# A change to a kernel

A Trainium2 kernel in Tile. Each change is traced through the code before it is run; then its result is given, and at the end why.

## The inputs

From the reference program:

~~~python
D_MODEL = 1024
BATCH = 1
SEQ = 128
DEPTH = 2
DEC_BATCH = 1
DEC_SEQ = 512
PAST_LEN = 128
GRID_W = 64
POS_BASE = 10000.0
EPS = 1e-6
N_MOD = 9
D_FF = 2816
N_HEADS_A = 16
HEAD_DIM_A = 64
D_INNER_A = N_HEADS_A * HEAD_DIM_A
N_GROUPS_A = 2
D_STATE = 128
CONV_A = 5
SSD_CHUNK = 128
D_XBC = D_INNER_A + 2 * N_GROUPS_A * D_STATE
POOL_WINDOWS = (2, 4, 8, 16)
N_POOL_GROUPS = len(POOL_WINDOWS)
POOL_GROUP_DIM = 128
D_POOL = N_POOL_GROUPS * POOL_GROUP_DIM
D_IN_EVEN = D_INNER_A + D_XBC + 2 * N_HEADS_A + D_POOL
D_OUT_EVEN = D_INNER_A + D_POOL
N_HEADS_C = 8
MLP_CHUNK = 128
D_C = 1024
HEAD_DIM_C = D_C // N_HEADS_C
D_D = 1024
CONV_D = 31
D_IN_ODD = 2 * D_C + 2 * D_D
D_OUT_ODD = D_C + D_D
N_EVEN = (DEPTH + 1) // 2
N_ODD = DEPTH // 2
kernel_name = 'hybrid_ssd_pool_gmlp_conformer_diffusion_step'
_first_inputs = setup_inputs
_narrow_inputs = setup_inputs
~~~

The reference program's inputs, by name, type and shape:

~~~text
x_prompt: float32 [1, 128, 1024]
x_sample: float32 [1, 512, 1024]
c: float32 [1, 1024]
state_ssd: float32 [1, 1, 2, 16, 64, 128]
c_ctx: float32 [1024]
w_mod: float32 [2, 1024, 9216]
b_mod: float32 [2, 9216]
norm_g: float32 [2, 3, 1024]
ffn_w_gate: float32 [2, 2, 1024, 2816]
ffn_w_up: float32 [2, 2, 1024, 2816]
ffn_w_down: float32 [2, 2, 2816, 1024]
ev_w_in: float32 [1, 1024, 3104]
ev_conv_w: float32 [1, 5, 1536]
ev_conv_b: float32 [1, 1536]
ev_dt_bias: float32 [1, 2, 16]
ev_a_log: float32 [1, 2, 16]
ev_d_skip: float32 [1, 16]
ev_ssd_norm_g: float32 [1, 1024]
ev_pool_w: float32 [1, 4, 128, 128]
ev_pool_scale: float32 [1, 512]
ev_w_out: float32 [1, 1536, 1024]
od_w_in: float32 [1, 1024, 4096]
od_v_ln_g: float32 [1, 1024]
od_v_ln_b: float32 [1, 1024]
od_sp_w: float32 [1, 8, 128, 128]
od_sp_b: float32 [1, 8, 128]
od_dw_w: float32 [1, 31, 1024]
od_dw_b: float32 [1, 1024]
od_cn_g: float32 [1, 1024]
od_cn_b: float32 [1, 1024]
od_w_out: float32 [1, 2048, 1024]
final_norm_g: float32 [1024]
~~~

## The kernel

This version passes the check below. Parts that the changes do not touch are left out, as marked.

~~~python
from contextlib import ExitStack
import numpy as np
import concourse.bass as bass
import concourse.bacc as bacc
import concourse.tile as tile
from concourse import mybir
from concourse.bass_utils import run_bass_kernel_spmd
F32 = mybir.dt.float32
F32R = mybir.dt.float32r
AF = mybir.ActivationFunctionType
ALU = mybir.AluOpType
PSUM = bass.MemoryType.PSUM
P = 128
D = 1024
KC = 8
T = 640
TH = 320
NP_TOK = 128
NCH = 5
DFF = 2816
NJ = 22
DEPTH = 2
NMOD = 9
NH = 16
EPS = 1e-6
WB = 9
S_UNITS = 5
DB = 8
RB = 3
PE_TAPS = 4
XW_EARLY = 150
CONV_LATE = 3000
CONV_AT = (0, 1, 4, 5, 9, 11, 14, 16)
SV_LAG = 3
LN_AT = 11
GRID_W = 64
GROUPS = ((0, 8), (8, 15), (15, 22))
POOL_WINDOWS = (2, 4, 8, 16)
CONV_A = 5
CONV_D = 31
A, B = 0, 1
SL = (slice(0, TH), slice(TH, T))
SEGS = (((0, 128, 1), (128, 320, 0)), ((320, 640, 0),))
CV = {}
_o = 0
for _n, _w in (("b_mod", 2 * 72), ("norm_g", 2 * 3 * 8), ("final_g", 8), ("ev_cw", 5 * 12), ("ev_cb", 12),
               ("ssd_g", 8), ("pool_s", 4), ("dskip", 8), ("dw_w", 31 * 8), ("dw_b", 8), ("cn_g", 8),
               ("cn_b", 8), ("vln_g", 8), ("vln_b", 8)):
    CV[_n] = _o
    _o += _w
NCV = _o
def build(tc, ap):
    nc = tc.nc
    V, S, TE, G = nc.vector, nc.scalar, nc.tensor, nc.gpsimd
    ctx = ExitStack()
    with ctx:
        ctx.enter_context(tc.manual_schedule(engines={mybir.EngineType.PE}))
        cpool = ctx.enter_context(tc.tile_pool(name="consts", bufs=1))
        wpool = ctx.enter_context(tc.tile_pool(name="weights", bufs=1))
        spool = ctx.enter_context(tc.tile_pool(name="slabs", bufs=24))
        tpool = ctx.enter_context(tc.tile_pool(name="temps", bufs=8))
        pspool = ctx.enter_context(tc.tile_pool(name="psum", bufs=8, space=PSUM))
        state = {"pool": None, "ctx": None, "raw": None}
        uid = [0]
        def nm(p):
            uid[0] += 1
            return f"{p}_{uid[0]}"
        def slab(dt=F32, where="s", cols=T):
            pool = spool if where == "s" else state["pool"]
            return pool.tile([P, cols], dt, tag="s", name=nm("slab"))
        yclose = []
        def open_phase(bufs, rb):
            state["ctx"] = ExitStack()
            state["pool"] = state["ctx"].enter_context(tc.tile_pool(name=nm("phase"), bufs=bufs, reuse_waits="tile"))
            state["raw"] = state["pool"]
            state["rb"] = rb
        def close_phase():
            if state["ctx"] is not None:
                state["ctx"].close()
                while yclose:
                    yclose.pop().close()
                state["ctx"] = None
                state["raw"] = None
        def tmp(cols=TH, dt=F32):
            return tpool.tile([P, cols], dt, tag="t", name=nm("tmp"))
        def psum(cols=512):
            return pspool.tile([P, cols], F32, tag="ps", name=nm("ps"))
        cv = cpool.tile([P, NCV], F32, name="cv")
        cst = cpool.tile([P, 3, P], F32, name="cst")
        ident, tri_le, tri_ge = cst[:, 0, :], cst[:, 1, :], cst[:, 2, :]
        ones_d = cpool.tile([P, P], F32, name="ones_d")
        ones_1 = cpool.tile([P, P], F32, name="ones_1")
        dummy = cpool.tile([P, 1], F32, name="dummy")
        eps_t = cpool.tile([P, 1], F32, name="eps_t")
        mod = cpool.tile([P, DEPTH, NMOD, KC, 2], F32, name="mod")
        G.memset(ones_d, 1.0 / D)
        G.memset(ones_1, 1.0)
        G.memset(eps_t, EPS)
        def cvc(name, i):
            o = CV[name] + i
            return cv[:, o:o + 1]
        units = {}
        plan = []
        def add_unit(key, src, n, m):
            units[key] = (src, n, m)
            plan.append(key)
        for L in range(DEPTH):
            def ffn_units(f):
                for gi, (j0, j1) in enumerate(GROUPS):
                    for j in range(j0, j1):
                        add_unit(("g", L, f, j), ap["wg"][L, f, j], 8, 128)
                        add_unit(("u", L, f, j), ap["wu"][L, f, j], 8, 128)
                    for m in range(8):
                        add_unit(("d", L, f, gi, m), ap["wd"][L, f, m, :, j0 * P:j1 * P], j1 - j0, 128)
# ... lines 115 to 139 left out
        LOOK = 2
        def load_unit(key):
            src, n, m = units[key]
            rp, rtag, rb = (wpool, "w", WB) if state["raw"] is None else (state["raw"], "raw", state["rb"])
            raw = rp.tile([P, n, m], F32, tag=rtag, name=nm("wr"), bufs=rb)
            nc.sync.dma_start(out=raw, in_=src.rearrange("p (n m) -> p n m", m=m))
            kind = key[0]
            if kind == "d" and not (key[3] == len(GROUPS) - 1 and key[4] < S_UNITS):
                pool, kw, step = state["pool"], dict(tag="wd", bufs=DB), n
            elif kind in ("d", "eoa", "ood"):
                pool, kw, step = (spool if key[-1] < S_UNITS else state["pool"]), dict(tag="s"), 4
            elif kind in ("eop", "ooc"):
                pool, kw, step = state["pool"], dict(tag="s"), 4
            else:
                pool, kw, step = wpool, dict(tag="w", bufs=WB), n
            his, los = [], []
            for k0 in range(0, n, step):
                k1 = min(n, k0 + step)
                hi = pool.tile([P, k1 - k0, m], F32R, name=nm("wh"), **kw)
                lo = pool.tile([P, k1 - k0, m], F32R, name=nm("wl"), **kw)
                S.copy(hi, raw[:, k0:k1, :])
                V.tensor_sub(lo, raw[:, k0:k1, :], hi)
                his += [hi[:, i, :] for i in range(k1 - k0)]
                los += [lo[:, i, :] for i in range(k1 - k0)]
            loaded[key] = (his, los)
        def prefetch(i):
            while wpos[0] < len(plan) and wpos[0] <= i:
                load_unit(plan[wpos[0]])
                wpos[0] += 1
        index = {k: i for i, k in enumerate(plan)}
        def W(key):
            prefetch(index[key] + LOOK)
            return loaded[key]
        mst = {}
        def open_mod():
            mst["ctx"] = ExitStack()
            mst["pool"] = mst["ctx"].enter_context(tc.tile_pool(name=nm("modw"), bufs=1, side="right",
                                                                reuse_waits="tile"))
            mst["crow"] = [mst["pool"].tile([P, D], F32, tag=f"crow{i}", name=nm("crow")) for i in range(2)]
            for i, t in enumerate(mst["crow"]):
                nc.scalar.dma_start(out=t, in_=ap["cc"][i].partition_broadcast(P))
                S.activation(out=t, in_=t, func=AF.Silu)
        def close_mod():
            mst["ctx"].close()
        def mod_items():
            for L in range(DEPTH):
                for idxs in ((0, 1), (2,), (3, 4), (5,), (6, 7), (8,)):
                    if L == 0 and idxs == (0, 1):
                        continue
                    for c in range(KC):
                        for idx in idxs:
                            yield L, idx, c
        items = mod_items()
        done = set()
        def mod_item(L, idx, c):
            w = state["raw"].tile([P, D], F32, tag="raw", name=nm("wm"), bufs=state["rb"])
            nc.sync.dma_start(out=w, in_=ap["wm"][L, idx * KC + c])
            for cond in range(2):
                junk = mst["pool"].tile([P, D], mybir.dt.bfloat16, tag="junk", name=nm("junk"), bufs=1)
                V.tensor_tensor_reduce(out=junk, in0=w, in1=mst["crow"][cond], scale=1.0,
                                       scalar=cvc("b_mod", L * 72 + idx * KC + c), op0=ALU.mult, op1=ALU.add,
                                       accum_out=mod[:, L, idx, c, cond:cond + 1])
            m = mod[:, L, idx, c, :]
            if idx in (1, 4, 7):
                V.tensor_scalar(out=m, in0=m, scalar1=1.0, scalar2=cvc("norm_g", (L * 3 + idx // 3) * 8 + c),
                                op0=ALU.add, op1=ALU.mult)
            elif idx in (2, 8):
                V.tensor_scalar(out=m, in0=m, scalar1=0.5, scalar2=None, op0=ALU.mult)
            done.add((L, idx, c))
        def pump(n):
            for _ in range(n):
                it = next(items, None)
                if it is None:
                    return
                mod_item(*it)
        def need_mod(L, idx):
            while any((L, idx, c) not in done for c in range(KC)):
                pump(1)
        def mcol(L, idx, c, cond):
            return mod[:, L, idx, c, cond:cond + 1]
        x = [slab() for _ in range(KC)]
        acc = [None, None]
        def stats(H, src):
            sq = tmp()
            S.activation(out=sq, in_=src, func=AF.Square)
            if acc[H] is None:
                acc[H] = sq
            else:
                V.tensor_add(acc[H], acc[H], sq)
        def finish(H):
            ps = psum()
            TE.matmul(ps[:, :TH], lhsT=ones_d, rhs=acc[H], start=True, stop=True)
            rs = tmp()
            S.activation(out=rs, in_=ps[:, :TH], func=AF.Sqrt, bias=eps_t)
            V.reciprocal(rs, rs)
            acc[H] = None
            return rs
        def split(src, hi, lo):
            S.copy(hi, src)
            V.tensor_sub(lo, src, hi)
        def apply_mod(H, c, rs, L, isc, ish, hnh, hnl):
            t = tmp()
            o = SL[H].start
            for (a, b, cond) in SEGS[H]:
                V.scalar_tensor_tensor(out=t[:, a - o:b - o], in0=x[c][:, a:b], scalar=mcol(L, isc, c, cond),
                                       in1=rs[:, a - o:b - o], op0=ALU.mult, op1=ALU.mult)
                S.activation(out=hnh[c][:, a:b], in_=t[:, a - o:b - o], func=AF.Identity,
                             bias=mcol(L, ish, c, cond))
                V.scalar_tensor_tensor(out=hnl[c][:, a:b], in0=t[:, a - o:b - o], scalar=mcol(L, ish, c, cond),
                                       in1=hnh[c][:, a:b], op0=ALU.add, op1=ALU.subtract)
        def mm3(ps, wh, wl, xh, xl, start, stop):
            TE.matmul(ps, lhsT=wh, rhs=xh, start=start, stop=False)
            TE.matmul(ps, lhsT=wh, rhs=xl, start=False, stop=False)
            TE.matmul(ps, lhsT=wl, rhs=xh, start=False, stop=stop)
        def run_units(H, keys, hnh, hnl, kouter=False, mid=None):
            pss = []
            ws = []
            for key in keys:
                ws.append(W(key))
                pss.append(psum())
            def one(i, k):
                wh, wl = ws[i]
                m = units[keys[i]][2]
                mm3(pss[i][:m, :TH], wh[k], wl[k], hnh[k][:, SL[H]], hnl[k][:, SL[H]], k == 0, k == 7)
            if kouter:
                for k in range(8):
                    for i in range(len(keys)):
                        one(i, k)
                    if mid and k in mid:
                        mid[k]()
            else:
                for i in range(len(keys)):
                    for k in range(8):
                        one(i, k)
            return pss
        def x_update(H, m, ps, L, gidx):
            o = SL[H].start
            for (a, b, cond) in SEGS[H]:
                V.scalar_tensor_tensor(out=x[m][:, a:b], in0=ps[:, a - o:b - o], scalar=mcol(L, gidx, m, cond),
                                       in1=x[m][:, a:b], op0=ALU.mult, op1=ALU.add)
        def out_task(H, m, key, sh, sl, L, gidx, last):
            wh, wl = W(key)
            n = len(sh)
            ps = psum()
            for k in range(n):
                mm3(ps[:, :TH], wh[k], wl[k], sh[k][:, SL[H]], sl[k][:, SL[H]], k == 0, k == n - 1)
            x_update(H, m, ps, L, gidx)
            if last:
                stats(H, x[m][:, SL[H]])
        def out_phase(keys, sh, sl, L, gidx, last, nxt=None, lag=3):
            if not last:
                for m in range(8):
                    for H in (A, B):
                        out_task(H, m, keys[m], sh, sl, L, gidx, False)
                return None
            seq = []
            for i in range(8 + lag):
                if i < 8:
                    seq.append((A, i))
                if i >= lag:
                    seq.append((B, i - lag))
            ra = None
            for (H, m) in seq:
                out_task(H, m, keys[m], sh, sl, L, gidx, True)
                if H == A and m == 5:
                    S.activation(out=dummy, in_=acc[A][:, 0:1], func=AF.Sqrt)
                if H == B and m == 8 - lag:
                    ra = finish(A)
                    if nxt:
                        nxt(A, ra, range(0, 2))
            if nxt:
                nxt(A, ra, range(2, KC))
        def boundary(first_keys, L, isc, ish, prev):
            need_mod(L, isc)
            need_mod(L, ish)
            hnh = [None] * KC
            hnl = [None] * KC
            def nxt(H, rs, cs):
                if cs[0] == 0 and H == A:
                    prefetch(index[first_keys[-1]])
                    for c in range(KC):
                        hnh[c] = slab(F32R)
                        hnl[c] = slab(F32R)
                for c in cs:
                    apply_mod(H, c, rs, L, isc, ish, hnh, hnl)
            prev(nxt)
            def mid():
                nxt(B, finish(B), range(KC))
            pa = run_units(A, first_keys, hnh, hnl, kouter=True, mid={1: mid})
            close_phase()
            return hnh, hnl, pa
        def startup(keys):
            sctx = ExitStack()
            sp = sctx.enter_context(tc.tile_pool(name="startup", bufs=1, side="right"))
            ccol = sp.tile([P, 2 * KC], F32, name="ccol")
            nc.scalar.dma_start(out=ccol, in_=ap["ccol"])
            posr = sp.tile([P, 4, 8], F32, name="posr")
            posc = sp.tile([P, 4, 64], F32, name="posc")
# ... lines 338 to 341 left out
            msel = sp.tile([P, 2], F32, name="msel")
# ... lines 343 to 346 left out
            for b in range(4):
                w = sp.tile([P, KC, 512], F32, name=f"wm0_{b}")
# ... lines 349 to 352 left out
            scol = sp.tile([P, KC, 32], F32, name="scol")
# ... lines 354 to 363 left out
            def block(b):
# ... lines 365 to 370 left out
                r = sp.tile([P, 512], F32, tag="r", name=nm("r"), bufs=2)
# ... lines 372 to 390 left out
            def main(b):
                for c in (2 * b, 2 * b + 1):
                    for H in (A, B):
                        for (wh, wl), ps in zip(ws, pss[H]):
                            mm3(ps[:, :TH], wh[c], wl[c], hnh[c][:, SL[H]], hnl[c][:, SL[H]], c == 0, c == 7)
# ... lines 396 to 409 left out
            def post(H, j, pg, pu):
                if j not in hh:
                    hh[j] = slab(F32R, "p")
                    hl[j] = slab(F32R, "p")
                sg = tmp()
                S.activation(out=sg, in_=pg[:, :TH], func=AF.Silu)
                V.tensor_mul(sg, sg, pu[:, :TH])
                split(sg, hh[j][:, SL[H]], hl[j][:, SL[H]])
# ... lines 418 to 446 left out
            def last(nxt):
                j0, j1 = GROUPS[-1]
                out_phase([("d", L, f, len(GROUPS) - 1, m) for m in range(8)], [hh[j] for j in range(j0, j1)],
                          [hl[j] for j in range(j0, j1)], L, ig, True, nxt)
            return last
        def c5(t):
            return t.rearrange("p (c t) -> p c t", t=P)
        def psum5():
            return ((psum(), 0, 3), (psum(), 3, 5))
        def ps5_at(ps, c, rows=slice(0, P)):
            t, c0, _ = ps[0] if c < 3 else ps[1]
            return t[rows, (c - c0) * P:(c - c0 + 1) * P]
        def even(prev):
# ... lines 460 to 465 left out
            def big(name, shape, dt=F32):
                return ph.tile(shape, dt, tag=name, name=nm(name), bufs=1)
            def pad_tile(n, zeros):
                t = ph.tile([P, n], F32, tag="s", name=nm("pad"))
                for a, b in zeros:
                    G.memset(t[:, a:b], 0.0)
                return t
            def fill(H, ps, pad, p0, s0):
                o = SL[H].start
                for (a, b, cond) in SEGS[H]:
                    d = a + p0 if cond == 1 else a - P + s0
                    S.copy(pad[:, d:d + b - a], ps[:, a - o:b - o])
# ... lines 478 to 481 left out
            def conv_post(H, u, ps):
# ... lines 483 to 489 left out
                ac = ph.tile([P, 642], F32, tag="s", name=nm("cacc"))
# ... lines 491 to 504 left out
            def pool_post(H, u, ps):
# ... lines 506 to 515 left out
                for step in range(g + 1):
                    nx = ph.tile([P, 664], F32, tag="s", name=nm("pl"))
# ... lines 518 to 531 left out
            def pool_mm(g):
                yph[g] = slab(F32R)
                ypl[g] = slab(F32R)
                for H in (A, B):
                    ps = psum()
                    TE.matmul(ps[:, :TH], lhsT=poolw[:, g, :], rhs=pooled[g][:, SL[H]], start=True, stop=True)
                    t = tmp()
                    S.activation(out=t, in_=ps[:, :TH], func=AF.Copy, scale=cvc("pool_s", g))
                    split(t, yph[g][:, SL[H]], ypl[g][:, SL[H]])
# ... lines 541 to 551 left out
            dtr = ph.tile([32, T], F32, tag="s", name="dtr")
# ... lines 553 to 557 left out
            def dt_post(H, ps):
                S.copy(dtr[:, SL[H]], ps[:32, :TH])
# ... lines 560 to 564 left out
                def small():
                    return tmp(NCH * 32).rearrange("p (c h) -> p c h", h=32)
# ... lines 567 to 582 left out
                def small():
                    return tmp(NCH * 32).rearrange("p (c h) -> p c h", h=32)
# ... lines 585 to 613 left out
            def b_chain(g):
                ps = psum5()
                for c in range(NCH):
                    TE.matmul(ps5_at(ps, c), lhsT=bc[g][:, c * P:(c + 1) * P], rhs=ident, start=True, stop=True)
                btok[g] = slab(F32, "p")
                for t, c0, c1 in ps:
                    S.copy(btok[g][:, c0 * P:c1 * P], t[:, :(c1 - c0) * P])
            def score_chain(g):
                ps = psum5()
                for c in range(NCH):
                    TE.matmul(ps5_at(ps, c), lhsT=bc[g][:, c * P:(c + 1) * P], rhs=bc[2 + g][:, c * P:(c + 1) * P],
                              start=True, stop=True)
                sle[g], sge[g] = slab(F32, "p"), slab(F32, "p")
                for t, c0, c1 in ps:
                    n = c1 - c0
                    for dst, tri in ((sle[g], tri_le), (sge[g], tri_ge)):
                        V.tensor_mul(c5(dst)[:, c0:c1, :], c5(t[:, :n * P]),
                                     tri[:, None, :].to_broadcast([P, n, P]))
            dt_post(A, pa[0])
            for i in range(3):
                conv_post(A, i, pa[1 + i])
            pb = run_units(B, first, hnh, hnl, kouter=True)
            dt_post(B, pb[0])
            for i in range(3):
                conv_post(B, i, pb[1 + i])
            eop = [("eop", m) for m in range(8)]
            side = {3: dt_chain, 7: cum_chain, 8: lambda: b_chain(0), 10: lambda: score_chain(0)}
            for u in range(3, 12):
                for H in (A, B):
# ... lines 643 to 646 left out
            def z_task(H, j):
                def f():
                    ps, = run_units(H, [("ei", 12 + j)], hnh, hnl)
                    if H == A:
                        z[j] = slab(F32, "p")
                    S.copy(z[j][:, SL[H]], ps[:, :TH])
                    if H == B and j % 2 == 1:
                        for i in (j - 1, j):
                            S.activation(out=z[i], in_=z[i], func=AF.Silu)
                return f
            def pool_task(H, g):
                def f():
                    ps, = run_units(H, [("ei", 20 + g)], hnh, hnl)
                    pool_post(H, 20 + g, ps)
                return f
            fillers = [z_task(H, j) for j in range(8) for H in (A, B)]
            fillers += [pool_task(H, g) for g in range(4) for H in (A, B)]
            def fill_one():
                if fillers:
                    fillers.pop(0)()
            xt, hf, hb, yps = {}, {}, {}, {}
            def tr_part(j):
                hf[j], hb[j] = slab(F32, "p"), slab(F32, "p")
                nc.sync.dma_start(out=hf[j][:, P:2 * P], in_=ap["st"][0, :, j * P:(j + 1) * P])
                nc.sync.dma_start(out=hb[j][:, 4 * P:5 * P], in_=ap["st"][1, :, j * P:(j + 1) * P])
                ps = psum5()
                for c in range(NCH):
                    TE.matmul(ps5_at(ps, c), lhsT=xs[j][:, c * P:(c + 1) * P], rhs=ident, start=True, stop=True)
                xt[j] = slab(F32, "p")
                for t, c0, c1 in ps:
                    S.copy(xt[j][:, c0 * P:c1 * P], t[:, :(c1 - c0) * P])
            xws = {}
            def xw_part(j):
                xws[j] = []
                for d in range(2):
                    xw = slab(F32, "p")
                    w = wst[:, :, 16 * d + 2 * j:16 * d + 2 * j + 2]
                    with tc.high_priority(offset=XW_EARLY):
                        V.tensor_mul(xw.rearrange("p (c h q) -> p c h q", c=NCH, h=2),
                                     xt[j].rearrange("p (c h q) -> p c h q", c=NCH, h=2),
                                     w[:, :, :, None].to_broadcast([P, NCH, 2, 64]))
                    xws[j].append(xw)
            def st_part(j):
                g = j // 4
                pst = []
                for d, cs in ((0, (0, 1, 2, 3)), (1, (0, 2, 3, 4))):
                    xw = xws[j][d]
                    p = psum()
                    for i, c in enumerate(cs):
                        TE.matmul(p[:, i * P:(i + 1) * P], lhsT=btok[g][:, c * P:(c + 1) * P],
                                  rhs=xw[:, c * P:(c + 1) * P], start=True, stop=True)
                    pst.append(p)
                fin = ph.tile([P, 2, P], F32, tag="fin", name=nm("fin"), bufs=1)
                for d in range(2):
                    S.copy(fin[:, d, :], pst[d][:, 0:P])
                nc.sync.dma_start(out=ap["ns"][:, :, j * P:(j + 1) * P].rearrange("d n q -> n d q"), in_=fin)
                for i in range(3):
                    for e in range(2):
# ... lines 705 to 715 left out
            def head_part(h):
                g = h // 8
                pf, pbk = psum5(), psum5()
                for pp, hh in ((pf, h), (pbk, 16 + h)):
                    for t, c0, c1 in pp:
                        TE.matmul(t[:, :(c1 - c0) * P], lhsT=sel[:, hh:hh + 1].to_broadcast([64, P]),
                                  rhs=rows[:, c0 * P:c1 * P], start=True, stop=True)
                E = slab(F32, "p")
                for c in range(NCH):
                    S.activation(out=c5(E)[:, c, :], in_=ps5_at(pf, c), func=AF.Identity, bias=nfb[:, c, h:h + 1])
                ctf, ctb = slab(F32, "p"), slab(F32, "p")
                for ct, pp in ((ctf, pf), (ctb, pbk)):
                    S.activation(out=ct[:, P:3 * P], in_=pp[0][0][:, P:3 * P], func=AF.Exp)
                    S.activation(out=ct[:, 3 * P:], in_=pp[1][0][:, :2 * P], func=AF.Exp)
                for c in range(NCH):
                    V.scalar_tensor_tensor(out=c5(E)[:, c, :], in0=ps5_at(pbk, c), scalar=nfb[:, c, 16 + h:17 + h],
                                           in1=c5(E)[:, c, :], op0=ALU.add, op1=ALU.min)
                S.activation(out=E, in_=E, func=AF.Exp)
                for ct in (ctf, ctb):
                    V.tensor_mul(ct[:, P:], ct[:, P:], bc[2 + g][:, P:])
                Gm = slab(F32, "p")
                for c in range(NCH):
                    S.activation(out=c5(Gm)[:, c, :], in_=c5(sge[g])[:, c, :], func=AF.Copy,
                                 scale=dt[:, c, 16 + h:17 + h])
                for c in range(NCH):
                    V.scalar_tensor_tensor(out=c5(Gm)[:, c, :], in0=c5(sle[g])[:, c, :], scalar=dt[:, c, h:h + 1],
# ... lines 742 to 744 left out
            def y_part(j):
                yp = psum5()
                for c in range(NCH):
                    for w in range(3 if c > 0 else 1):
                        for e in range(2):
                            q = slice(e * 64, e * 64 + 64)
                            Gm, ctf, ctb = heads[2 * j + e]
                            l, r = ((xt[j], Gm), (hf[j], ctf), (hb[j], ctb))[w]
                            TE.matmul(ps5_at(yp, c, q), lhsT=c5(l)[:, c, q], rhs=c5(r)[:, c, :],
                                      start=(w == 0), stop=(w == 2 or c == 0))
                for t, c0, c1 in yp:
                    sl = slice(c0 * P, c1 * P)
                    V.scalar_tensor_tensor(out=xs[j][:, sl], in0=xs[j][:, sl], scalar=cvc("dskip", j),
                                           in1=t[:, :(c1 - c0) * P], op0=ALU.mult, op1=ALU.add)
                    V.tensor_mul(z[j][:, sl], z[j][:, sl], xs[j][:, sl])
                for H in (A, B):
                    stats(H, z[j][:, SL[H]])
            tr_part(0)
            xw_part(0)
# ... lines 764 to 791 left out
            for j in range(8):
                yah.append(slab(F32R, "p"))
                yal.append(slab(F32R, "p"))
            for H in (A, B):
                for j in range(8):
                    t = tmp()
                    V.scalar_tensor_tensor(out=t, in0=z[j][:, SL[H]], scalar=cvc("ssd_g", j), in1=rs_y[H],
                                           op0=ALU.mult, op1=ALU.mult)
                    split(t, yah[j][:, SL[H]], yal[j][:, SL[H]])
            def last(nxt):
                out_phase([("eoa", m) for m in range(8)], yah, yal, 0, 5, True, nxt)
            return last
        def odd(prev):
            first = [("oga", 0), ("ogg", 0), ("oga", 1), ("ogg", 1)]
            hnh, hnl, pa = boundary(first, 1, 4, 3, prev)
            pump(1000)
            close_mod()
            open_phase(22, 2)
            ph = state["pool"]
            vctx = ExitStack()
            vp = vctx.enter_context(tc.tile_pool(name="vpool", bufs=1, side="right", reuse_waits="tile"))
            vbig = vp.tile([P, NCH, D], F32, name="vbig")
            spw = vp.tile([P, 8, P], F32, name="spw")
            spb = vp.tile([P, 8, P], F32, name="spb")
            vst = vp.tile([P, NCH, 2, 6], F32, name="vst")
            vmv = vp.tile([P, NCH, 2], F32, name="vmv")
            vrs = vp.tile([P, NCH, 1], F32, name="vrs")
            nc.scalar.dma_start(out=spw, in_=ap["spw"].rearrange("p (h t) -> p h t", t=P))
            nc.scalar.dma_start(out=spb, in_=ap["spb"][0].rearrange("(h t) -> h t", t=P).partition_broadcast(P))
            pads = {}
            co = {}
            def conv(j):
                pad = pads.pop(j)
                dg = ph.tile([P, PE_TAPS, P], F32, tag="s", name=nm("diag"))
                for i in range(PE_TAPS):
                    S.activation(out=dg[:, i, :], in_=ident, func=AF.Copy, scale=cvc("dw_w", i * 8 + j))
                ac = ph.tile([P, 655], F32, tag="s", name=nm("cacc"))
                for q0, q1 in ((0, 328), (328, 655)):
                    ps = psum()
                    for i in range(PE_TAPS):
                        TE.matmul(ps[:, :q1 - q0], lhsT=dg[:, i, :], rhs=pad[:, i + q0:i + q1],
                                  start=(i == 0), stop=(i == PE_TAPS - 1))
                    S.activation(out=ac[:, q0:q1], in_=ps[:, :q1 - q0], func=AF.Identity, bias=cvc("dw_b", j))
                with tc.high_priority(offset=-CONV_LATE):
                    for i in range(PE_TAPS, CONV_D - 1):
                        V.scalar_tensor_tensor(out=ac, in0=pad[:, i:i + 655], scalar=cvc("dw_w", i * 8 + j), in1=ac,
                                               op0=ALU.mult, op1=ALU.add)
                    co[j] = slab(F32, "p")
                    i = CONV_D - 1
                    for a, b, d in ((0, 128, 0), (128, 640, 15)):
                        V.scalar_tensor_tensor(out=co[j][:, a:b], in0=pad[:, a + d + i:b + d + i],
                                               scalar=cvc("dw_w", i * 8 + j), in1=ac[:, a + d:b + d],
                                               op0=ALU.mult, op1=ALU.add)
            def bg(slot):
                for j, at in enumerate(CONV_AT):
                    if at == slot:
                        conv(j)
            def glu_post(H, j, pga, pgg):
                if H == A:
                    t = ph.tile([P, 685], F32, tag="s", name=nm("pad"))
                    for a, b in ((0, 15), (143, 158), (670, 685)):
                        G.memset(t[:, a:b], 0.0)
                    pads[j] = t
                sg = tmp()
                S.activation(out=sg, in_=pgg[:, :TH], func=AF.Sigmoid)
                o = SL[H].start
                for (a, b, cond) in SEGS[H]:
                    d = a + 15 if cond == 1 else a + 30
                    V.tensor_mul(pads[j][:, d:d + b - a], sg[:, a - o:b - o], pga[:, a - o:b - o])
            glu_post(A, 0, pa[0], pa[1])
            glu_post(A, 1, pa[2], pa[3])
            pb = run_units(B, first, hnh, hnl, kouter=True)
            glu_post(B, 0, pb[0], pb[1])
            glu_post(B, 1, pb[2], pb[3])
            for j in range(2, 8):
                for H in (A, B):
                    pga, pgg = run_units(H, [("oga", j), ("ogg", j)], hnh, hnl)
                    glu_post(H, j, pga, pgg)
                    if H == A:
                        bg(j - 2)
            for hh in range(2):
                ps = psum()
                TE.matmul(ps[:, :512], lhsT=ones_1, rhs=spw[:, 4 * hh:4 * hh + 4, :].rearrange("p h t -> p (h t)"),
                          start=True, stop=True)
                for h in range(4 * hh, 4 * hh + 4):
                    V.scalar_tensor_tensor(out=spb[:, h, :], in0=ps[:, (h % 4) * P:(h % 4 + 1) * P],
                                           scalar=cvc("vln_b", h), in1=spb[:, h, :], op0=ALU.mult, op1=ALU.add)
            for q in range(2):
                pv = [psum() for _ in range(NCH)]
                for kp in range(4):
                    wh, wl = W(("ov", q, kp))
                    for kk in range(2):
                        k = 2 * kp + kk
                        for c in range(NCH):
                            tk = slice(c * P, (c + 1) * P)
                            TE.matmul(pv[c], lhsT=hnh[k][:, tk], rhs=wh[kk], start=(k == 0), stop=False)
                            TE.matmul(pv[c], lhsT=hnh[k][:, tk], rhs=wl[kk], start=False, stop=False)
                            TE.matmul(pv[c], lhsT=hnl[k][:, tk], rhs=wh[kk], start=False, stop=(k == 7))
                    bg(6 + 4 * q + kp)
                for c in range(NCH):
                    S.activation(out=vbig[:, c, q * 512:(q + 1) * 512], in_=pv[c], func=AF.Gelu_apprx_tanh)
                    V.bn_stats(vst[:, c, q, :], vbig[:, c, q * 512:(q + 1) * 512])
            for c in range(NCH):
                V.bn_aggr(vmv[:, c, :], vst[:, c, :, :])
            S.activation(out=vrs, in_=vmv[:, :, 1:2], func=AF.Sqrt, bias=eps_t)
            V.reciprocal(vrs, vrs)
            for c in range(NCH):
# ... lines 899 to 902 left out
            def sv(j):
                ps = psum5()
                for c in range(NCH):
                    TE.matmul(ps5_at(ps, c), lhsT=vbig[:, c, j * P:(j + 1) * P], rhs=spw[:, j, :], start=True, stop=True)
                u = yc[j]
                for t, c0, c1 in ps:
                    n = c1 - c0
                    w = tmp(n * P) if n * P <= TH else slab(F32, "p")[:, :n * P]
                    V.scalar_tensor_tensor(out=c5(w), in0=c5(t[:, :n * P]), scalar=cvc("vln_g", j),
                                           in1=spb[:, j:j + 1, :].to_broadcast([P, n, P]), op0=ALU.mult, op1=ALU.add)
                    V.tensor_mul(u[:, c0 * P:c1 * P], u[:, c0 * P:c1 * P], w)
            for j in range(8):
                for H in (A, B):
                    pu, = run_units(H, [("ou", j)], hnh, hnl)
                    if H == A:
                        yc[j] = slab(F32, "p")
                    S.activation(out=yc[j][:, SL[H]], in_=pu[:, :TH], func=AF.Gelu_apprx_tanh)
                bg(14 + j)
                if j >= SV_LAG:
                    sv(j - SV_LAG)
            for j in range(8 - SV_LAG, 8):
                sv(j)
            for j in range(8):
                ych.append(slab(F32R))
                ycl.append(slab(F32R))
                split(yc[j], ych[j], ycl[j])
            vctx.close()
            yctx = ExitStack()
            yp = yctx.enter_context(tc.tile_pool(name="ypool", bufs=10, side="right", reuse_waits="tile"))
            ydh, ydl = [], []
            for j in range(8):
                ydh.append(yp.tile([P, T], F32R, tag="s", name=nm("ydh")))
                ydl.append(slab(F32R, "p") if j >= 2 else yp.tile([P, T], F32R, tag="s", name=nm("ydl")))
            pm, pq = {}, {}
            def ln_sum(H, js):
                if js[0] == 0:
                    pm[H] = psum()
                for j in js:
                    TE.matmul(pm[H][:, :TH], lhsT=ones_d, rhs=co[j][:, SL[H]], start=(j == 0), stop=(j == 7))
            def ln_sq(H):
                pq[H] = psum()
                for j in range(8):
                    V.tensor_sub(co[j][:, SL[H]], co[j][:, SL[H]], pm[H][:, :TH])
                    sq = tmp()
                    S.activation(out=sq, in_=co[j][:, SL[H]], func=AF.Square)
                    TE.matmul(pq[H][:, :TH], lhsT=ones_d, rhs=sq, start=(j == 0), stop=(j == 7))
            def ln_out(H):
                rs = tmp()
                S.activation(out=rs, in_=pq[H][:, :TH], func=AF.Sqrt, bias=eps_t)
                V.reciprocal(rs, rs)
                for j in range(8):
                    t = tmp()
                    V.scalar_tensor_tensor(out=t, in0=co[j][:, SL[H]], scalar=cvc("cn_g", j), in1=rs,
                                           op0=ALU.mult, op1=ALU.mult)
                    S.activation(out=t, in_=t, func=AF.Silu, bias=cvc("cn_b", j))
                    split(t, ydh[j][:, SL[H]], ydl[j][:, SL[H]])
            steps = {LN_AT: lambda: (ln_sum(A, range(8)), ln_sum(B, range(8))),
                     LN_AT + 2: lambda: (ln_sq(A), ln_out(A)), LN_AT + 4: lambda: (ln_sq(B), ln_out(B))}
            for i in range(16):
                if i in steps:
                    steps[i]()
                out_task((A, B)[i % 2], i // 2, ("ooc", i // 2), ych, ycl, 1, 5, False)
            yclose.append(yctx)
            def last(nxt):
                out_phase([("ood", m) for m in range(8)], ydh, ydl, 1, 5, True, nxt)
            return last
        pv = ffn(0, 0, None)
        pv = even(pv)
        pv = ffn(0, 1, pv)
        pv = ffn(1, 0, pv)
        pv = odd(pv)
        pv = ffn(1, 1, pv)
        def final(H, rs, cs):
            for c in cs:
                t = tmp()
                V.scalar_tensor_tensor(out=t, in0=x[c][:, SL[H]], scalar=cvc("final_g", c), in1=rs,
                                       op0=ALU.mult, op1=ALU.mult)
                nc.sync.dma_start(out=ap["yT"][:, c, SL[H]], in_=t)
        pv(final)
        final(B, finish(B), range(KC))
        close_phase()
def chunk_cols(a):
    a = np.asarray(a)
    return np.ascontiguousarray(a.reshape(-1, P).T)
def constants():
    f = np.float32
    eye = np.eye(P, dtype=f)
    le = np.triu(np.ones((P, P), f))
    ge = np.tril(np.ones((P, P), f))
    cst = np.concatenate([eye, le, ge], axis=1)
    sel = np.concatenate([np.eye(32, dtype=f), np.eye(32, dtype=f)], axis=0)
    quarter = D // 4
    freqs = np.exp((f(-np.log(10000.0)) * np.arange(quarter, dtype=f) / f(quarter)).astype(f)).astype(f)
    ar = np.arange(8, dtype=f)[:, None] * freqs
    ac = np.arange(GRID_W, dtype=f)[:, None] * freqs
    rowp = np.concatenate([np.sin(ar), np.cos(ar)], axis=1).astype(f)
    colp = np.concatenate([np.sin(ac), np.cos(ac)], axis=1).astype(f)
    posr = np.ascontiguousarray(rowp.T.reshape(4, P, 8).transpose(1, 0, 2).reshape(P, 32))
    posc = np.ascontiguousarray(colp.T.reshape(4, P, GRID_W).transpose(1, 0, 2).reshape(P, 4 * GRID_W))
    pinv = np.zeros((4, T), f)
    for gi, win in enumerate(POOL_WINDOWS):
        for o, n in ((0, NP_TOK), (NP_TOK, T - NP_TOK)):
            t = np.arange(n)
            lo = np.clip(t - win // 2, 0, n)
            hi = np.clip(t - win // 2 + win, 0, n)
            pinv[gi, o:o + n] = f(1.0) / (hi - lo).astype(f)
    msel = np.zeros((P, 2), f)
    for g in range(4):
        msel[32 * g, 0] = 1.0
        msel[32 * g + 1, 1] = 1.0
    return dict(cst=cst, sel=sel, msel=msel, posr=posr, posc=posc, pinv=pinv)
def layout(i):
    i = {k: np.asarray(v) for k, v in i.items()}
    c = np.ascontiguousarray
    r = {}
    xt = np.concatenate([i["x_prompt"][0], i["x_sample"][0]], axis=0).T
    r["xT"] = c(xt.reshape(KC, P, T).transpose(1, 0, 2))
    for k, n in (("wg", "ffn_w_gate"), ("wu", "ffn_w_up")):
        r[k] = c(i[n].reshape(DEPTH, 2, KC, P, NJ, P).transpose(0, 1, 4, 3, 2, 5).reshape(DEPTH, 2, NJ, P, D))
    r["wd"] = c(i["ffn_w_down"].reshape(DEPTH, 2, NJ, P, KC, P).transpose(0, 1, 4, 3, 2, 5)
                .reshape(DEPTH, 2, KC, P, NJ * P))
    def blocks(w):
        k, m = w.shape
        return c(w.reshape(k // P, P, m // P, P).transpose(2, 1, 0, 3).reshape(m // P, P, k))
    w = i["ev_w_in"][0]
    zz, bx, bb, bd, bp = w[:, 0:1024], w[:, 1024:2048], w[:, 2048:2560], w[:, 2560:2592], w[:, 2592:3104]
    r["wei"] = blocks(np.concatenate([bb, bx, zz, bp], axis=1))
    r["wdt"] = c(bd.reshape(KC, P, 32).transpose(1, 0, 2).reshape(P, 256))
    r["weo"] = blocks(i["ev_w_out"][0])
    w = i["od_w_in"][0]
    r["woi"] = blocks(np.concatenate([w[:, 0:1024], w[:, 2048:4096]], axis=1))
    r["wov"] = c(w[:, 1024:2048].reshape(4, 2, P, 2, 512).transpose(3, 0, 2, 1, 4).reshape(2, 4, P, 1024))
    r["woo"] = blocks(i["od_w_out"][0])
    r["wm"] = c(i["w_mod"].transpose(0, 2, 1).reshape(DEPTH, 72, P, D))
    r["wm0"] = c(i["w_mod"][0, :, 0:2048].reshape(KC, P, 2, 4, 256).transpose(3, 1, 0, 2, 4).reshape(4, P, KC * 512))
    r["ccol"] = c(np.stack([i["c"][0], i["c_ctx"]], axis=1).reshape(KC, P, 2).transpose(1, 0, 2).reshape(P, 2 * KC))
    r["cc"] = c(np.stack([i["c"][0], i["c_ctx"]], axis=0))
    r["cvec"] = c(np.concatenate([
        chunk_cols(i["b_mod"]), chunk_cols(i["norm_g"]), chunk_cols(i["final_norm_g"]),
        chunk_cols(i["ev_conv_w"][0]), chunk_cols(i["ev_conv_b"][0]), chunk_cols(i["ev_ssd_norm_g"][0]),
        chunk_cols(i["ev_pool_scale"][0]), chunk_cols(np.repeat(i["ev_d_skip"][0], 64)),
        chunk_cols(i["od_dw_w"][0]), chunk_cols(i["od_dw_b"][0]), chunk_cols(i["od_cn_g"][0]),
        chunk_cols(i["od_cn_b"][0]), chunk_cols(i["od_v_ln_g"][0]), chunk_cols(i["od_v_ln_b"][0])], axis=1))
    r["hrow"] = c(np.stack([i["ev_dt_bias"][0].reshape(32), i["ev_a_log"][0].reshape(32)], axis=0)[None])
    r["poolw"] = c(i["ev_pool_w"][0].transpose(1, 0, 2).reshape(P, 512))
    r["spw"] = c(i["od_sp_w"][0].transpose(2, 0, 1).reshape(P, 1024))
    r["spb"] = c(i["od_sp_b"][0].reshape(1, 1024))
    r["st"] = c(i["state_ssd"][0, 0].transpose(0, 3, 1, 2).reshape(2, P, 1024))
    r.update(constants())
    return r
def kernel(**inputs):
    arrays = layout(inputs)
    nc = bacc.Bacc("TRN2", target_bir_lowering=False, num_devices=1)
    ap = {k: nc.dram_tensor(f"in_{k}", v.shape, F32, kind="ExternalInput").ap() for k, v in arrays.items()}
    ap["yT"] = nc.dram_tensor("out_y", (P, KC, T), F32, kind="ExternalOutput").ap()
    ap["ns"] = nc.dram_tensor("out_s", (2, P, D), F32, kind="ExternalOutput").ap()
    with tile.TileContext(nc) as tc:
        build(tc, ap)
    res = run_bass_kernel_spmd(nc, [{f"in_{k}": v for k, v in arrays.items()}], core_ids=[0]).results[0]
    y = res["out_y"].transpose(2, 1, 0).reshape(T, D)
    ns = res["out_s"].reshape(2, P, NH, 64).transpose(0, 2, 3, 1)
    return (np.ascontiguousarray(y[None, :NP_TOK]), np.ascontiguousarray(y[None, NP_TOK:]),
            np.ascontiguousarray(ns[None, None]))
~~~

## The check

Each version is built for the chip and then run in the instruction-level simulator with its race detector on. The run must end, and the outputs must be finite and agree with the reference within bounds. A version can fail by a data race, a semaphore race, a deadlock, NaN or inf, wrong values, a read of memory that it has not written, or a refusal by the build. The simulator fills memory that was never written with NaN and refuses most reads of bytes that still belong to an earlier tile. Tile gives a tile its slot at its first write; tiles of one tag take their slots in the order in which the code first writes them, while other ready work may be reordered; a deadlock over slots is found when the kernel is built.

## Change 1, to the kernel above

~~~diff
--- before.py
+++ after.py
@@ -27,7 +27,10 @@
 S_UNITS = 5
 DB = 8
 RB = 3
-PE_TAPS = 4
+PE_TAPS = 16
+RW = 655 + PE_TAPS - 4
+REPS = 1
+OB = 17
 XW_EARLY = 150
 CONV_LATE = 3000
 CONV_AT = (0, 1, 4, 5, 9, 11, 14, 16)
@@ -806,7 +809,7 @@
             hnh, hnl, pa = boundary(first, 1, 4, 3, prev)
             pump(1000)
             close_mod()
-            open_phase(22, 2)
+            open_phase(OB, 2)
             ph = state["pool"]
             vctx = ExitStack()
             vp = vctx.enter_context(tc.tile_pool(name="vpool", bufs=1, side="right", reuse_waits="tile"))
@@ -820,17 +823,32 @@
             nc.scalar.dma_start(out=spb, in_=ap["spb"][0].rearrange("(h t) -> h t", t=P).partition_broadcast(P))
             pads = {}
             co = {}
+            cw = vp.tile([P, 8, 8, 4], F32, name="cw")
+            nc.scalar.dma_start(out=cw, in_=ap["dw4"].rearrange("p (j m q) -> p j m q", m=8, q=4))
+            id4 = vp.tile([P, 32], F32, name="id4")
+            nc.scalar.dma_start(out=id4, in_=ap["id4"])
+            reps = {}
+            def rep(j):
+                R = ph.tile([P, 4, RW], F32, tag="rep", name=nm("rep"), bufs=REPS)
+                for r in range(4):
+                    for q in range(4):
+                        nc.sync.dma_start(out=R[32 * r:32 * r + 32, q, :], in_=pads[j][32 * q:32 * q + 32, r:r + RW])
+                reps[j] = R
             def conv(j):
                 pad = pads.pop(j)
-                dg = ph.tile([P, PE_TAPS, P], F32, tag="s", name=nm("diag"))
-                for i in range(PE_TAPS):
-                    S.activation(out=dg[:, i, :], in_=ident, func=AF.Copy, scale=cvc("dw_w", i * 8 + j))
+                R = reps.pop(j)
+                dg = ph.tile([P, PE_TAPS // 4, 4, 32], F32, tag="s", name=nm("diag"))
+                for m in range(PE_TAPS // 4):
+                    V.tensor_mul(dg[:, m], id4[:, None, :].to_broadcast([P, 4, 32]),
+                                 cw[:, j, m, :, None].to_broadcast([P, 4, 32]))
                 ac = ph.tile([P, 655], F32, tag="s", name=nm("cacc"))
                 for q0, q1 in ((0, 328), (328, 655)):
                     ps = psum()
-                    for i in range(PE_TAPS):
-                        TE.matmul(ps[:, :q1 - q0], lhsT=dg[:, i, :], rhs=pad[:, i + q0:i + q1],
-                                  start=(i == 0), stop=(i == PE_TAPS - 1))
+                    for m in range(PE_TAPS // 4):
+                        for q in range(4):
+                            TE.matmul(ps[32 * q:32 * q + 32, :q1 - q0], lhsT=dg[:, m, q, :],
+                                      rhs=R[:, q, 4 * m + q0:4 * m + q1],
+                                      start=(m == 0), stop=(m == PE_TAPS // 4 - 1))
                     S.activation(out=ac[:, q0:q1], in_=ps[:, :q1 - q0], func=AF.Identity, bias=cvc("dw_b", j))
                 with tc.high_priority(offset=-CONV_LATE):
                     for i in range(PE_TAPS, CONV_D - 1):
@@ -858,6 +876,8 @@
                 for (a, b, cond) in SEGS[H]:
                     d = a + 15 if cond == 1 else a + 30
                     V.tensor_mul(pads[j][:, d:d + b - a], sg[:, a - o:b - o], pga[:, a - o:b - o])
+                if H == B:
+                    rep(j)
             glu_post(A, 0, pa[0], pa[1])
             glu_post(A, 1, pa[2], pa[3])
             pb = run_units(B, first, hnh, hnl, kouter=True)
@@ -1010,7 +1030,7 @@
     for g in range(4):
         msel[32 * g, 0] = 1.0
         msel[32 * g + 1, 1] = 1.0
-    return dict(cst=cst, sel=sel, msel=msel, posr=posr, posc=posc, pinv=pinv)
+    return dict(cst=cst, sel=sel, msel=msel, id4=np.tile(np.eye(32, dtype=f), (4, 1)), posr=posr, posc=posc, pinv=pinv)
 def layout(i):
     i = {k: np.asarray(v) for k, v in i.items()}
     c = np.ascontiguousarray
@@ -1043,6 +1063,8 @@
         chunk_cols(i["ev_pool_scale"][0]), chunk_cols(np.repeat(i["ev_d_skip"][0], 64)),
         chunk_cols(i["od_dw_w"][0]), chunk_cols(i["od_dw_b"][0]), chunk_cols(i["od_cn_g"][0]),
         chunk_cols(i["od_cn_b"][0]), chunk_cols(i["od_v_ln_g"][0]), chunk_cols(i["od_v_ln_b"][0])], axis=1))
+    dw = np.concatenate([i["od_dw_w"][0], np.zeros((1, D), np.float32)], axis=0)
+    r["dw4"] = c(dw.reshape(8, 4, 8, 4, 32).transpose(1, 4, 2, 0, 3).reshape(P, 256))
     r["hrow"] = c(np.stack([i["ev_dt_bias"][0].reshape(32), i["ev_a_log"][0].reshape(32)], axis=0)[None])
     r["poolw"] = c(i["ev_pool_w"][0].transpose(1, 0, 2).reshape(P, 512))
     r["spw"] = c(i["od_sp_w"][0].transpose(2, 0, 1).reshape(P, 1024))
~~~

### Trace

1. Hunks in order.
   - Constants: `PE_TAPS` 4→16, `RW = 655 + 16 - 4 = 667`, `REPS = 1`, `OB = 17`.
   - `open_phase(OB, 2)`: the odd phase's tag "s" goes from 22 slots to 17; raw keeps 2.
   - `cw` [P,8,8,4] and `id4` [P,32] are new in `vpool`, loaded on the ACT DMA queue. `rep(j)` is new, with tag "rep", one slot, and 16 DMAs on the SP queue. `conv` builds `dg` on VectorE and runs 4 × 4 matmuls into 32-partition slices of `ps`.
   - `glu_post` calls `rep(j)` for H == B.
   - Host: `id4` and `dw4` arrays.

2. Indices of the copies. `pads[j][32*q:32*q+32, r:r + RW]` reaches at most column 3 + 667 = 670, inside 685. `R[:, q, 4*m+q0:4*m+q1]` reaches at most 12 + 655 = 667 = `RW`. R[32r+p, q, 4m+t] equals pad[32q+p, 4m+r+t], so tap i = 4m + r. VectorE continues at `range(PE_TAPS, CONV_D - 1)`, i = 16..29, then tap 30. Taps 0..30 are each applied once.

3. Weights. `dw.reshape(8, 4, 8, 4, 32)` has axes (m, r, j, q, p), and `transpose(1, 4, 2, 0, 3)` gives (r, p) × (j, m, q), which is how `cw` is viewed. `id4` is eye(32) stacked four times, so dg[32r+p, m, q, p'] is nonzero only at p = p'. The matmul puts channel 32q+p' on output partition 32q+p'. These values are correct.

4. Are bytes written before use? The pad is zeroed at (0,15), (143,158), (670,685). Data fills 15..143 and 158..670, segment A then B. `rep(j)` follows the B multiply in the code, so all 685 columns have a writer. `reps.pop(0)` comes at j = 2 after `rep(0)`; `conv(2)` comes at slot 4, after `rep(2)`. Every `reps` entry exists by its pop: conv(3) at slot 5 runs in iteration j = 7, and conv(4..7) come later still.

5. PSUM. Is another quadrant's partial sum lost to `start=(m == 0)`? The Trainium skill (PSUM page) states that on trn2 the clear covers the bank times the 32-partition quadrants written. Each q owns one quadrant, so q = 1's start leaves q = 0's bits alone. All four outputs use K = 128 with different column tiles, and that page permits column tiles in one bank. 328 fp32 columns fit the bank. This holds.

6. Single "rep" slot. R1 needs R0 released by conv(0)'s matmuls, which come earlier in PE order than conv(1)'s. conv(0) needs R0, dg0 and PSUM, none of which waits for R1. The chain R0→conv0→R1→conv1 runs forward, and weight loads are not readers of R, so this tag makes no cycle.

7. Space. Rep takes 4·667·4 = 10672 bytes; `cw` and `id4` take 1152; together 11824. Five "s" slots of 685·4 = 2740 bytes give back 13700. The sum shrinks.

8. Now the 17 slots of "s". Which tiles share it late in `odd`? They include `co[j]` (`slab(F32, "p")`), `yc[j]`, the `sv` product for three chunks (3·128 = 384 > 320, hence a slab), and the `ooc` units: `elif kind in ("eop", "ooc")` gives `state["pool"]`, tag "s", step 4. An `ooc` unit has 8 K-chunks (`ych` has 8), so 2 hi + 2 lo = 4 slots.
   The `plan` entries for the odd half are left out. `W(key)` does `prefetch(index[key] + LOOK)` with LOOK = 2, and use order is ou 0..7 then ooc 0..7. In that order, W(ou 6) loads ooc 0 and W(ou 7) loads ooc 1.

9. First-write order in "s" from conv(7) (slot 16, j = 2): dg7, ac7, co7, yc3, w(sv0), yc4, w(sv1), yc5, w(sv2), then at j = 6 ooc0 ×4, yc6, w(sv3), and at j = 7 ooc1 ×4, yc7, w(sv4).
   Before ooc0: co0..7 = 8 and yc0..5 = 6, so 14. Four more make 18 against 17. Is that already a stop? yc0 can be released by `split(yc[j], ych[j], ycl[j])`, whose `ych` slots in `spool` come from `hnh`, free after the ou 7 matmuls. PE can reach those: ou6 A/B, sv3 and ou7 A/B hold at most 1+1+2+1+1 = 6 of 8 PSUM tiles, and their weights are in `wpool`. sv(0..2) are complete, so yc0, yc1, yc2 can be freed. The tag moves on here.

10. Continue: co 8, yc3, yc4, yc5 = 3, ooc0 4, total 15. yc6 makes 16 and w(sv3) 17. The sv3 product is consumed, then yc3 is split: the minimum is co 8 + yc4, yc5, yc6 + ooc0 4 = 15.
    Next in order come the four ooc1 tiles: 19 against 17. Two get slots; the third waits. Who can release one?
    - yc4, yc5, yc6: each is still to be read by its `sv`; sv(4) writes a slab for its three-chunk product, and that slab comes after ooc1 and yc7 in the tag. It is blocked.
    - ooc0: released after `out_task` A and B of m = 0, which need all of `ych`, including `ych[7]` from yc7. yc7 comes after ooc1. It is blocked.
    - co: read by `ln_sum`, `ln_sq`, `ln_out` from step `LN_AT` = 11 of the same loop, behind those out tasks in PE's manual order. Blocked.
    Every holder waits on a tile queued behind ooc1, which is a cycle.

11. Does the count agree with 22? There, 15 + 4 + yc7 + w(sv4) = 21, which fits, after which sv4..7 release yc one by one. The passing constant is consistent with this count, and 17 is two short at ooc1 and four short by w(sv4).

12. Later peak, briefly: at `ln_out(A)` co 8, ydl2..7 6, ooc6 and ooc7 8. The ooc units can drain on PE without `ydl`, leaving 14, so this place would not stop by itself. Early, at pad6, there are co0, co1 and pad2..6, far below 17.

13. Operands. VectorE `tensor_mul` into `dg[:, m]` reads two SBUF inputs, both starting at partition 0. The matmul output starts at 0/32/64/96, the legal column-tile positions. The DMAs move SBUF to SBUF on SP with partitions in dim 0 only. No refusal is found.

14. Weighing: the convolution arithmetic, PSUM quadrants and the rep slot hold. The fault is the cut of "s" to 17 slots, which cannot hold eight `co`, three unfinished `yc` and two prefetched `ooc` units. It rests on the left-out `plan` following use order. Given that, it stops on every schedule, and the forecast is a slot deadlock found at build.

Verdict before the run: it deadlocks (chance of passing: 17 in 100).

### Result

The version deadlocked.

~~~text
DeadlockException: Deadlock detected!
Tile wr_2927_20814 (needed by I-20815, InstDMACopy from kernel.py::148) is waiting for a slot of tag 'raw' of pool 'phase_2631' (bufs=2); all of that tag's slots are held by wr_2864_20584, wr_2920_20751.
Tile wh_2867_20590 (needed by I-20592, InstTensorCopy from kernel.py::163) is waiting for a slot of tag 's' of pool 'phase_2631' (bufs=17); all of that tag's slots are held by slab_2658_18587, slab_2677_18786, slab_2724_19265, slab_2743_19464, slab_2771_19754, slab_2787_19900, slab_2804_20112, slab_2821_20289, slab_2836_20395, slab_2846_20467, slab_2858_20543, wh_2853_20510, wh_2855_20514, wh_2865_20586, wl_2854_20511, wl_2856_20515, wl_2866_20587.
If the tiles on a line above must be live at the same time, raise bufs= for their tag or give some of them another tag.
  line 1081, in kernel: with tile.TileContext(nc) as tc:
~~~

## Trying a fix

Step 10 found it: `wh_2867` is ooc1's third tile; 8 `co`, 3 `yc`, 4 ooc0 and 2 ooc1 tiles hold all 17. The same cut leaves 6 `ydl` plus ood5, ood6, ood7: 18. The repair lets `ooc` and ood7 reuse the idle "rep" slot.

~~~diff
--- before.py
+++ after.py
@@ -150,7 +150,9 @@
             if kind == "d" and not (key[3] == len(GROUPS) - 1 and key[4] < S_UNITS):
                 pool, kw, step = state["pool"], dict(tag="wd", bufs=DB), n
+            elif kind == "ooc" or key == ("ood", 7):
+                pool, kw, step = state["pool"], dict(tag="rep", bufs=REPS), n
             elif kind in ("d", "eoa", "ood"):
                 pool, kw, step = (spool if key[-1] < S_UNITS else state["pool"]), dict(tag="s"), 4
-            elif kind in ("eop", "ooc"):
+            elif kind == "eop":
                 pool, kw, step = state["pool"], dict(tag="s"), 4
             else:
@@ -159,6 +161,10 @@
             for k0 in range(0, n, step):
                 k1 = min(n, k0 + step)
-                hi = pool.tile([P, k1 - k0, m], F32R, name=nm("wh"), **kw)
-                lo = pool.tile([P, k1 - k0, m], F32R, name=nm("wl"), **kw)
+                if kw["tag"] == "rep":
+                    pair = pool.tile([P, 2, n, m], F32R, name=nm("wp"), **kw)
+                    hi, lo = pair[:, 0, :, :], pair[:, 1, :, :]
+                else:
+                    hi = pool.tile([P, k1 - k0, m], F32R, name=nm("wh"), **kw)
+                    lo = pool.tile([P, k1 - k0, m], F32R, name=nm("wl"), **kw)
                 S.copy(hi, raw[:, k0:k1, :])
                 V.tensor_sub(lo, raw[:, k0:k1, :], hi)
~~~

A pair takes 8192 bytes of the 10672-byte slot, so space stays equal. Tag "s" then needs at most 8 `co`, 8 `yc` and one product, 17, and later 6 `ydl` plus 8 for ood5 and ood6, 14. The `ooc` pairs run one at a time: each waits for the B task before it, never for a later unit. The risks are the left-out plan order and a hidden value or race fault in the convolution; both look small. Chance of passing: 82 in 100.

The patched version passed the check.

The run confirms that the build finds slots for every tile and that the values agree; the patched version was not run on a chip. The patch cures the fault for the check and keeps the 16 taps, `OB = 17` and `REPS = 1`. It gives up an overlap: one `ooc` unit's split can no longer run ahead of the previous unit's output tasks. The count of 18 at ood7 assumes the left-out `plan` order, and no run tested the `("ood", 7)` condition alone. `OB = 21` without the patch would meet the peak of 21, if the space allows; it was not run.

## Why change 1 failed

The check states the rule that decides the case: a tile gets its slot at its first write, and tiles of one tag are first written in code order. A tag therefore stops when every release that could serve its next tile depends on that tile itself or on one queued behind it. The 22 slots of `open_phase(22, 2)` were enough, because the peak of 21 fitted. The raw line of the message is a consequence, since a raw tile stays held until its split is finished.

On a chip. The build stops while the instructions are being ordered, so no program exists and nothing reaches a chip.

The trace in hindsight. Steps 8 to 10 decided it, naming the exact tile: "Two get slots; the third waits". Step 8 rested on the left-out `plan` order, and the numbering of the held tiles agrees with it. Step 12 stopped its count at `ln_out(A)` and did not go on to the `ood` units that `kind in ("d", "eoa", "ood")` places in the same tag. The convolution values and the PSUM quadrants of steps 2 to 5 were first run in the patched version, which passed, so they hold there. The single "rep" slot of step 6 made no cycle in either build.

To carry over. When a pool's `bufs` is cut, list one tag's tiles in first-write order through the end of the phase, prefetched units included, and at each point count the tile being placed together with the earlier ones whose release depends on it or on a later tile in that order; the peak must fit the new number.
